# A change to a kernel

A Trainium2 kernel in Tile for eight cores. Each change is traced through the code before it is run; then its result is given, and at the end why.

## The inputs

From the reference program:

~~~python
D_MODEL = 1024
BATCH = 1
SEQ = 256
DEPTH = 1
CHUNK = 64
N_META = 16
META_PAD = CHUNK - N_META
D_MIX = D_MODEL
GLA_HEADS = 4
GLA_VAL = D_MIX // 2
GLA_DV = GLA_VAL // GLA_HEADS
GLA_KEY = GLA_VAL // 2
GLA_DK = GLA_KEY // GLA_HEADS
GLA_GATE_RANK = 16
GLA_TAU = 16.0
SSD_INNER = D_MIX - GLA_VAL
SSD_HEADDIM = 64
SSD_HEADS = SSD_INNER // SSD_HEADDIM
SSD_GROUPS = 2
SSD_HEADS_PER_GROUP = SSD_HEADS // SSD_GROUPS
SSD_STATE = 128
SSD_CONV = 4
SSD_CONV_CH = SSD_INNER + 2 * SSD_GROUPS * SSD_STATE
IN_SPLITS = (GLA_KEY, GLA_KEY, GLA_VAL, GLA_VAL, GLA_GATE_RANK, SSD_INNER, SSD_CONV_CH, SSD_HEADS)
D_IN_PROJ = sum(IN_SPLITS)
N_EXPERTS = 32
TOP_K = 4
D_FF = D_MODEL
SWIGLU_LIMIT = 7.0
SWIGLU_ALPHA = 1.702
MOE_BLOCK = 256
DEEPNORM_ALPHA = (2.0 * DEPTH) ** 0.25
DEEPNORM_BETA = (8.0 * DEPTH) ** -0.25
LN_EPS = 1e-5
RMS_EPS = 1e-6
kernel_name = "hymba_gla_ssd_deepnorm_moe"
~~~

The reference program's inputs, by name, type and shape, before any split over the cores:

~~~text
x: bfloat16 [1, 256, 1024]
meta_tokens: bfloat16 [16, 1024]
ln_in_g: bfloat16 [1024]
ln_in_b: bfloat16 [1024]
w_in: bfloat16 [1, 1024, 3096]
gla_w_a2: bfloat16 [1, 16, 256]
gla_b_a: bfloat16 [1, 256]
gla_norm_g: bfloat16 [1, 512]
ssd_conv_w: bfloat16 [1, 4, 1024]
ssd_conv_b: bfloat16 [1, 1024]
ssd_dt_bias: bfloat16 [1, 8]
ssd_a_log: bfloat16 [1, 8]
ssd_d: bfloat16 [1, 8]
ssd_norm_g: bfloat16 [1, 512]
w_out: bfloat16 [1, 1024, 1024]
ln1_g: bfloat16 [1, 1024]
ln1_b: bfloat16 [1, 1024]
router_w: bfloat16 [1, 1024, 32]
router_b: bfloat16 [1, 32]
moe_w_gate: bfloat16 [1, 32, 1024, 1024]
moe_w_up: bfloat16 [1, 32, 1024, 1024]
moe_b_gate: bfloat16 [1, 32, 1024]
moe_b_up: bfloat16 [1, 32, 1024]
moe_w_down: bfloat16 [1, 32, 1024, 1024]
moe_b_down: bfloat16 [1, 32, 1024]
ln2_g: bfloat16 [1, 1024]
ln2_b: bfloat16 [1, 1024]
~~~

## The kernel

This version passes the check below. Parts that the changes do not touch are left out, as marked.

~~~python
from concourse import mybir, bass
from concourse.kernels.custom_comms.mesh import tile_mesh_allgather_device, tile_mesh_alltoall_device
M8 = ("core_a", "core_b", "hbm")
M4 = ("core_a", "core_b")
CAP = 64
XC = 128
ALPHA = 2.0 ** 0.25
DEPTH = 4
PARTS = ((0, 512, 64), (512, 256, 32), (768, 256, 32))
def input_shard_spec():
    e = (None, M8, None, None)
    b = (None, M8, None)
    return {
        "moe_w_gate": e, "moe_w_up": e, "moe_w_down": e,
        "moe_b_gate": b, "moe_b_up": b, "moe_b_down": b,
        "gla_w_a2": (None, None, M4), "gla_b_a": (None, M4),
        "ssd_dt_bias": (None, M8), "ssd_a_log": (None, M8), "ssd_d": (None, M8),
    }
def kernel(tc, ins, outs):
    nc = tc.nc
    dt = mybir.dt
    bf, f32 = dt.bfloat16, dt.float32
    AF = mybir.ActivationFunctionType
    OP = mybir.AluOpType
    AX = mybir.AxisListType
    RG = [list(range(8))]
    out = outs[0]
    V, A, PE, G = nc.vector, nc.scalar, nc.tensor, nc.gpsimd
# ... lines 29 to 33 left out
    with contextlib.ExitStack() as es:
        cp = es.enter_context(tc.sbuf_pool(name="cp", bufs=1))
# ... lines 36 to 38 left out
        wu = cp.tile([128, 512], bf, name="wu")
        V.memset(wu[:], 0.0)
        eps = cp.tile([128, 2], f32, name="eps")
        V.memset(eps[:, 0:1], 1e-5)
        V.memset(eps[:, 1:2], 1e-6)
        def rstd(o, v, e):
            A.activation(out=o, in_=v, func=AF.Sqrt, bias=e)
            V.reciprocal(out=o, in_=o)
        idb = cp.tile([128, 128], bf, name="idb")
        V.memset(idb[:], 1.0)
        G.affine_select(out=idb[:], in_=idb[:], pattern=[[-1, 128]], compare_op=OP.is_equal, fill=0.0, base=0, channel_multiplier=1)
        onesb = cp.tile([128, 128], bf, name="onesb")
        V.memset(onesb[:], 1.0)
        T = m1.tile([128, 128], f32, name="T")
        V.memset(T[:], 1.0)
        V.memset(T[64:128, 0:64], 0.0)
        G.affine_select(out=T[:], in_=T[:], pattern=[[-1, 128]], compare_op=OP.is_gt, fill=0.0, base=0, channel_multiplier=1)
        T0 = m1.tile([128, 128], f32, name="T0")
        G.affine_select(out=T0[:], in_=T[:], pattern=[[0, 128]], compare_op=OP.is_gt, fill=0.0, base=16, channel_multiplier=-1)
        IND = m1.tile([128, 2, 2], f32, name="IND")
# ... lines 59 to 61 left out
        G.affine_select(out=IND[:, 1, 0:1], in_=IND[:, 0, 0:1], pattern=[[0, 1]], compare_op=OP.is_gt, fill=0.0, base=16, channel_multiplier=-1)
        Ls = cp.tile([128, 128], bf, name="Ls")
        G.affine_select(out=Ls[:], in_=onesb[:], pattern=[[1, 128]], compare_op=OP.is_gt, fill=0.0, base=0, channel_multiplier=-1)
        onesr = m1.tile([128, 272], bf, name="onesr")
        V.memset(onesr[:], 1.0)
        a1 = m1.tile([17, 272], bf, name="a1")
        V.memset(a1[:], 1.0)
        jk0 = cp.tile([128, 2], f32, name="jk0")
        A.activation(out=jk0[:], in_=eps[:], func=AF.Sqrt)
        jkv = cp.tile([128, 8], f32, name="jkv")
# ... lines 72 to 74 left out
        def ps(shape, d, tag, bufs):
            return psA.tile(shape, d, name=f"ps_{tag}", tag=tag, bufs=bufs)
        def warm(n):
            for _ in range(n):
                p = psA.tile([128, 512], f32, name="ps_warm", tag="ms", bufs=2)
                PE.matmul(out=p[:], lhsT=wu[:, 0:128], rhs=wu[:], start=True, stop=True)
        warm(14)
        x = ins["x"][0]
        P0 = cp.tile([16, 128], bf, name="P0")
        P1 = cp.tile([48, 128], bf, name="P1")
        V.memset(P1[:], 0.0)
        xm = m1.tile([16, 1024], bf, name="xm")
        xt = [m1.tile([128, 1024], bf, name=f"xt{t}") for t in range(2)]
        for t in range(2):
            nc.sync.dma_start(out=xt[t][:], in_=x[t * 128:(t + 1) * 128, :])
        A.dma_start(out=xm[:], in_=ins["meta_tokens"][:, :])
        r8 = lambda n: ins[n][:].rearrange("(k p) -> k p", p=128)
        A.dma_start(out=P0[0:8, :], in_=r8("ln_in_g"))
        A.dma_start(out=P0[8:16, :], in_=r8("ln_in_b"))
        win = ins["w_in"][0].rearrange("(k p) c -> p k c", p=128)
        W = m1.tile([128, 8, 658], bf, name="W")
        cA, cK, cQ, cB, cC = 0, 16, 274, 402, 530
        pa, pc = pid // 2, pid // 4
        def wl(col, n, src):
            nc.sync.dma_start(out=W[:, :, col:col + n], in_=win[:, :, src])
        wl(cA, 16, slice(1536, 1552))
        wt = {}
        stream, small = [], []
        def wdma(o, i):
            d = nc.sync.dma_start(out=o, in_=i)
            if len(stream) >= DEPTH:
                tc.add_manual_dep(d.ins, stream[-DEPTH].ins.name, mybir.DependencyInfo(mybir.DependencyClass.Sync, mybir.DependencyReason.DATA), reason="bound the queue")
            stream.append(d)
            if small and len(stream) > 1:
                o, i = small.pop(0)
                nc.sync.dma_start(out=o, in_=i)
        gate0 = wp.tile([128, 8192], bf, name="wgate", tag="w")
# ... lines 112 to 121 left out
        wa = m1.tile([17, 64], bf, name="wa")
        nc.sync.dma_start(out=wa[0:16, :], in_=ins["gla_w_a2"][0])
        nc.sync.dma_start(out=wa[16:17, :], in_=ins["gla_b_a"][:, :])
        sc = cp.tile([128, 3], bf, name="sc")
        for i, n in enumerate(("ssd_dt_bias", "ssd_a_log", "ssd_d")):
            nc.sync.dma_start(out=sc[:, i:i + 1], in_=ins[n][:, :].broadcast_to([128, 1]))
        cw, cb = ins["ssd_conv_w"][0], ins["ssd_conv_b"]
        pcg = pidg // 4
        G.dma_start(out=P1[0:4, 64:128], in_=cw[:, ds(pidg * 64, 64)])
        G.dma_start(out=P1[4:8, :], in_=cw[:, ds(pcg * 128 + 512, 128)])
        G.dma_start(out=P1[8:12, :], in_=cw[:, ds(pcg * 128 + 768, 128)])
        G.dma_start(out=P1[12:13, 64:128], in_=cb[:, ds(pidg * 64, 64)])
        G.dma_start(out=P1[13:14, :], in_=cb[:, ds(pcg * 128 + 512, 128)])
        G.dma_start(out=P1[14:15, :], in_=cb[:, ds(pcg * 128 + 768, 128)])
        G.dma_start(out=P1[16:24, :], in_=ins["ln1_g"][0].rearrange("(k p) -> k p", p=128))
        G.dma_start(out=P1[24:32, :], in_=ins["ln1_b"][0].rearrange("(k p) -> k p", p=128))
        G.dma_start(out=P1[32:40, 0:64], in_=ins["gla_norm_g"][0].rearrange("(r p) -> r p", p=64))
        G.dma_start(out=P1[32:40, 64:128], in_=ins["ssd_norm_g"][0].rearrange("(r p) -> r p", p=64))
        G4 = cp.tile([8, 64], bf, name="G4")
        def wload(n, e):
            first = (n, e) == ("gate", 0)
            t_ = gate0 if first else wp.tile([128, 8192], bf, name=f"w{n}", tag="w")
            tv = t_[:].rearrange("p (k c) -> p k c", k=8)
            v = ins[f"moe_w_{n}"][0, e].rearrange("(k p) c -> p k c", p=128)
            for k in range(1 if first else 0, 8):
                wdma(tv[:, k, :], v[:, k, :])
            wt[n, e] = tv
        def dload(j, e0):
            c0, n, _ = PARTS[j]
            m = 1024 // n
            t_ = wp.tile([128, 8192], bf, name=f"wd{j}", tag="w")
            tv = t_[:].rearrange("p (e k c) -> p e k c", e=m, k=8)
            for e in range(m):
                v = ins["moe_w_down"][0, e0 + e].rearrange("(k p) c -> p k c", p=128)
                for k in range(0, 8, m):
                    wdma(tv[:, e, k:k + m, :], v[:, k:k + m, c0:c0 + n])
                wt["down", j, e0 + e] = tv[:, e]
        Wo = cp.tile([128, 8, 128], bf, name="Wo")
        wo = ins["w_out"][0]
        rwf = cp.tile([128, 8, 32], bf, name="rwf")
        gb8 = cp.tile([128, 2, 8], bf, name="gb8")
        rws = cp.tile([128, 33], bf, name="rws")
        rbb = cp.tile([128, 32], bf, name="rbb")
        Bg = cp.tile([64, 128], bf, name="Bg")
        Bd = cp.tile([128, 1024], bf, name="Bd")
        for i, v in enumerate((ins["ln_in_g"], ins["ln_in_b"], ins["ln1_g"], ins["ln1_b"])):
            v = v[:] if len(v.shape) == 1 else v[0]
            small.append((G4[2 * i:2 * i + 1, :], v[ds(pid * 64, 64)].unsqueeze(0)))
            small.append((G4[2 * i + 1:2 * i + 2, :].rearrange("o (h c) -> o h c", h=2), v[512:1024].rearrange("(h q) -> h q", h=2)[:, ds(pid * 32, 32)].unsqueeze(0)))
        for u in range(2):
            for c0, _, w in PARTS:
                lo = c0 // 8
                small.append((Wo[64 * u:64 * u + 64, :, lo:lo + w], wo[512 * u:512 * u + 512, ds(pid * w + c0, w)].rearrange("(r p) c -> p r c", p=64)))
        small.append((rwf[:], ins["router_w"][0].rearrange("(p k) e -> p k e", k=8)))
        small.append((gb8[:, 0, :], ins["ln1_g"][0].rearrange("(p k) -> p k", k=8)))
        small.append((gb8[:, 1, :], ins["ln1_b"][0].rearrange("(p k) -> p k", k=8)))
        for c0, _, w in PARTS:
            lo = c0 // 8
            small.append((rws[lo:lo + w, 0:32], ins["router_w"][0][ds(pid * w + c0, w), :]))
            small.append((rws[lo:lo + w, 32:33], ins["ln1_g"][0][ds(pid * w + c0, w)].unsqueeze(1)))
        small.append((rbb[:], ins["router_b"][:, :].broadcast_to([128, 32])))
        g2r = cp.tile([2, 1024], bf, name="g2r")
        for i, n in enumerate(("ln2_g", "ln2_b")):
            small.append((g2r[i:i + 1, :], ins[n][:, :]))
        for i, n in enumerate(("moe_b_gate", "moe_b_up")):
            small.append((Bg[32 * i:32 * i + 32, :], ins[n][0].rearrange("e (f p) -> (e f) p", p=128)))
        small.append((Bd[0:4, :], ins["moe_b_down"][0]))
        for e in range(4):
            wload("gate", e)
            wload("up", e)
        pp = ps([128, 16], bf, "tr", 2)
        PE.transpose(out=pp[:], in_=P0[:], identity=idb[0:16, 0:16])
        PT0 = cp.tile([128, 16], f32, name="PT0")
        V.tensor_copy(PT0[:], pp[:])
        GI, BI = 0, 8
        CX, CBI, G1, B1, NG = 0, 12, 16, 24, 32
        hT = m1.tile([128, 8, 272], bf, name="hT")
        mvs = m1.tile([128, 3, 2], f32, name="mvs")
        rsv = m1.tile([128, 3], f32, name="rsv")
        xns = []
        tiles = [(xt[0], 128, 16), (xt[1], 128, 144), (xm, 16, 0)]
        jm = m1.tile([16, 1024], bf, name="xn2")
        ms1 = m1.tile([16, 2], f32, name="ms1")
        A.activation(out=jm[:], in_=xm[:], func=AF.Copy, scale=1.0 / 1024, accum_out=mvs[0:16, 2, 0:1])
        nm0 = m1.tile([16, 1], f32, name="nm0")
        A.mul(out=nm0[:], in_=mvs[0:16, 2, 0:1], mul=-1.0)
        A.activation(out=jm[:], in_=xm[:], func=AF.Square, bias=nm0[:], accum_out=ms1[:, 0:1])
        A.activation(out=rsv[0:16, 2:3], in_=ms1[:, 0:1], func=AF.Sqrt, bias=eps[0:16, 0:1], scale=1.0 / 1024)
        for i in range(2):
            st = m1.tile([128, 2, 6], f32, name=f"st{i}")
            for j in range(2):
                V.bn_stats(out=st[:, j, :], in_=xt[i][:, j * 512:(j + 1) * 512])
            V.bn_aggr(out=mvs[:, i, :], in_=st[:])
            A.activation(out=rsv[:, i:i + 1], in_=mvs[:, i, 1:2], func=AF.Sqrt, bias=eps[:, 0:1])
        trs = [ps([128, 2, 272], bf, "pj", 4) for _ in range(4)]
        for i, (xx, n, c0) in enumerate(tiles):
            V.reciprocal(out=rsv[0:n, i:i + 1], in_=rsv[0:n, i:i + 1])
            xn = jm if i == 2 else m1.tile([n, 1024], bf, name=f"xn{i}")
            V.tensor_scalar(out=xn[:], in0=xx[:], scalar1=mvs[0:n, i, 0:1], scalar2=rsv[0:n, i:i + 1], op0=OP.subtract, op1=OP.mult)
            for k in range(8):
                PE.transpose(out=trs[k // 2][:, k % 2, c0:c0 + n], in_=xn[:, k * 128:(k + 1) * 128], identity=idb[0:n, 0:n])
            warm(2)
        for k in range(8):
            if (k // 2) % 2:
# ... lines 226 to 228 left out
        def proj_cm(lo, m):
            p = ps([128, 272], f32, "pj", 4)
            for k in range(8):
                PE.matmul(out=p[0:m, :], lhsT=W[:, k, lo:lo + m], rhs=hT[:, k, :], start=(k == 0), stop=(k == 7))
            return p
        pa1 = proj_cm(cA, 16)
        V.tensor_copy(a1[0:16, :], pa1[0:16, :])
        pp1 = ps([128, 48], bf, "tr", 2)
        PE.transpose(out=pp1[:], in_=P1[:], identity=idb[0:48, 0:48])
        PT = cp.tile([128, 48], f32, name="PT")
        V.tensor_copy(PT[:], pp1[:])
        PTh = m1.tile([128, 16], f32, name="PTh")
        V.tensor_scalar(out=PTh[:], in0=PT[:, 0:16], scalar1=0.5, scalar2=None, op0=OP.mult)
        diag = m1.tile([128, 15, 128], bf, name="diag")
# ... lines 243 to 246 left out
        for t in range(3):
            p = ps([128, 257], f32, "pj", 4)
            for k in range(8):
                PE.matmul(out=p[:], lhsT=hT[:, k, win_c[t]:win_c[t] + 128], rhs=W[:, k, cK:cK + 257], start=(k == 0), stop=(k == 7))
            tm.append(p)
        pg = ps([128, 3, 64], f32, "ms", 2)
        for t in range(3):
            PE.matmul(out=pg[:, t, :], lhsT=a1[:, win_c[t]:win_c[t] + 128], rhs=wa[:], start=True, stop=True)
        SP_ = m1.tile([128, 3, 65], f32, name="SP_")
        kv = m1.tile([128, 3, 128], bf, name="kv")
        hx = m1.tile([128, 2, 128], f32, name="hx")
# ... lines 258 to 263 left out
        ea = m1.tile([128, 1], f32, name="ea")
# ... lines 265 to 267 left out
        d128 = m1.tile([128, 3, 128], f32, name="d128")
        V.tensor_copy(d128[:], SP_[:, :, 64:65].broadcast_to([128, 3, 128]))
        psf = ps([128, 3, 65], f32, "ms", 2)
        for t in range(3):
            PE.matmul(out=psf[:, t, :], lhsT=(T if t else T0)[:], rhs=SP_[:, t, :], start=True, stop=True)
        ptot = ps([128, 12], f32, "ms", 2)
        for t in range(3):
            ind = IND[:, 0 if t else 1, :]
            PE.matmul(out=ptot[0:64, 2 * t:2 * t + 2], lhsT=SP_[:, t, 0:64], rhs=ind, start=True, stop=True)
            PE.matmul(out=ptot[:, 6 + 2 * t:8 + 2 * t], lhsT=d128[:, t, :], rhs=ind, start=True, stop=True)
        esf = m1.tile([128, 3, 65], f32, name="esf")
        A.activation(out=esf[:, :, 0:64], in_=psf[:, :, 0:64], func=AF.Exp, scale=-1.0 / 16)
        A.activation(out=esf[:, :, 64:65], in_=psf[:, :, 64:65], func=AF.Exp, scale=ea[:])
        etg = m1.tile([64, 6], f32, name="etg")
        A.activation(out=etg[:], in_=ptot[0:64, 0:6], func=AF.Exp, scale=-1.0 / 16)
        ets = m1.tile([128, 6], f32, name="ets")
        A.activation(out=ets[:], in_=ptot[:, 6:12], func=AF.Exp, scale=ea[:])
        kd = m1.tile([128, 3, 64], bf, name="kd")
        V.tensor_tensor(out=kd[:], in0=kv[:, :, 0:64], in1=esf[:, :, 0:64], op=OP.mult)
        wd_ = m1.tile([128, 3], f32, name="wd_")
        V.tensor_tensor(out=wd_[:], in0=SP_[:, :, 64], in1=esf[:, :, 64], op=OP.mult)
        iof = m1.tile([128, XC], f32, name="iof")
        G.iota(iof[:], pattern=[[1, XC]], base=1, channel_multiplier=0, allow_small_or_imprecise_dtypes=True)
        iot = cp.tile([128, XC], bf, name="iot")
        G.tensor_copy(iot[:], iof[:])
        idf = cp.tile([128, 128], f32, name="idf")
        G.tensor_copy(idf[:], idb[:])
        E4 = cp.tile([128, 4, CAP], bf, name="E4")
        G.memset(E4[:], 2.0)
        G.affine_select(out=E4[:], in_=E4[:], pattern=[[-1, 4], [0, CAP]], compare_op=OP.is_equal, fill=0.0, base=0, channel_multiplier=1)
        D8 = cp.tile([8, 8, 64], bf, name="D8")
        G.memset(D8[:], 1.0)
        G.affine_select(out=D8[:], in_=D8[:], pattern=[[-1, 8], [0, 64]], compare_op=OP.is_equal, fill=0.0, base=0, channel_multiplier=1)
        Wos = Wo
        for r in range(8):
            G.tensor_scalar(out=Wos[:, r, :], in0=Wo[:, r, :], scalar1=PT[:, NG + r:NG + r + 1], scalar2=None, op0=OP.mult)
        ups = []
        qT = m1.tile([64, 272], bf, name="qT")
        for g, (lo, nm) in enumerate(((cQ, "x"), (cB, "b"), (cC, "c"))):
            p = proj_cm(lo, 128)
            up = m1.tile([128, 275], bf, name=f"up{nm}")
            V.memset(up[:, 0:3], 0.0)
            if g == 1:
                A.copy(out=up[:, 3:275], in_=p[:])
            else:
                V.tensor_copy(up[:, 3:275], p[:])
            if g == 0:
                V.tensor_scalar(out=qT[:], in0=up[0:64, 3:275], scalar1=0.125, scalar2=None, op0=OP.mult)
            ups.append(up)
        cvs = []
        for g in range(3):
            p = ps([128, 272], f32, "pj", 4)
            for j in range(4):
                PE.matmul(out=p[:], lhsT=diag[:, 4 * g + j, :], rhs=ups[g][:, j:j + 272], start=(j == 0), stop=False)
            PE.matmul(out=p[:], lhsT=diag[:, 12 + g, :], rhs=onesr[:], start=False, stop=True)
            th = m1.tile([128, 272], f32, name=f"th{g}", tag="th", bufs=2)
            A.activation(out=th[:], in_=p[:], func=AF.Tanh)
            cv = m1.tile([128, 272], bf, name=f"cv{g}")
            V.scalar_tensor_tensor(out=cv[:], in0=th[:], scalar=1.0, in1=p[:], op0=OP.add, op1=OP.mult)
            cvs.append(cv)
        thz = m1.tile([128, 2, 128], f32, name="thz")
        A.activation(out=thz[:], in_=hx[:], func=AF.Tanh)
        sl = m1.tile([128, 2, 128], f32, name="sl")
        V.scalar_tensor_tensor(out=sl[:], in0=thz[:], scalar=1.0, in1=hx[:], op0=OP.add, op1=OP.mult)
        gm = m1.tile([8, 8, 64], bf, name="gm")
        G.tensor_tensor(out=gm[:], in0=D8[:], in1=G4[:].unsqueeze(1).broadcast_to([8, 8, 64]), op=OP.mult)
        pgs = ps([128, 512], f32, "ms", 2)
        PE.matmul(out=pgs[:], lhsT=onesb[0:8, :], rhs=gm[:].rearrange("p j c -> p (j c)"), start=True, stop=True)
        gsl = cp.tile([128, 4, 128], f32, name="gsl")
        A.mul(out=gsl[:].rearrange("p j c -> p (j c)"), in_=pgs[:], mul=ALPHA)
        ahs = cp.tile([128, 2, 128], f32, name="ahs")
        for t in range(2):
            for c0, _, w in PARTS:
                G.tensor_scalar(out=ahs[:, t, c0 // 8:c0 // 8 + w], in0=xt[t][:, ds(pidg * w + c0, w)], scalar1=mvs[:, t, 0:1], scalar2=rsv[:, t:t + 1], op0=OP.subtract, op1=OP.mult)
        G.tensor_tensor(out=ahs[:], in0=ahs[:], in1=gsl[:, 0:1, :].broadcast_to([128, 2, 128]), op=OP.mult)
        G.tensor_tensor(out=ahs[:], in0=ahs[:], in1=gsl[:, 1:2, :].broadcast_to([128, 2, 128]), op=OP.add)
        grw = cp.tile([128, 32], f32, name="grw")
        G.tensor_tensor(out=grw[:], in0=rws[:, 0:32], in1=rws[:, 32:33].broadcast_to([128, 32]), op=OP.mult)
        onesf = cp.tile([128, 128], f32, name="onesf")
        G.memset(onesf[:], 1.0)
        grf = cp.tile([128, 8, 64], f32, name="grf")
        for i in range(2):
            G.tensor_tensor(out=grf[:, :, 32 * i:32 * i + 32], in0=rwf[:], in1=gb8[:, i, :].unsqueeze(2).broadcast_to([128, 8, 32]), op=OP.mult)
        ptr = ps([128, 3, 192], bf, "tr", 2)
        for t in range(3):
            PE.transpose(out=ptr[:, t, 0:128], in_=cvs[1][:, win_c[t]:win_c[t] + 128], identity=idb[:])
            PE.transpose(out=ptr[:, t, 128:192], in_=cvs[0][64:128, win_c[t]:win_c[t] + 128], identity=idb[64:128, 64:128])
        btm = m1.tile([128, 3, 128], bf, name="btm")
        A.copy(out=btm[:], in_=ptr[:, :, 0:128])
        xw = m1.tile([128, 3, 64], bf, name="xw")
        for t in range(3):
            V.tensor_scalar(out=xw[:, t, :], in0=ptr[:, t, 128:192], scalar1=wd_[:, t:t + 1], scalar2=None, op0=OP.mult)
        xsD = m1.tile([128, 2, 64], f32, name="xsD")
        V.tensor_scalar(out=xsD[:], in0=ptr[:, 1:3, 128:192], scalar1=sc[:, 2:3], scalar2=None, op0=OP.mult)
        UA = ps([128, 3, 128], f32, "pj", 4)
        UB = ps([128, 2, 128], f32, "pj", 4)
        chunks = [(0, 0, 16, UA, 0), (1, 0, 64, UA, 1), (1, 64, 64, UB, 0), (2, 0, 64, UA, 2), (2, 64, 64, UB, 1)]
        for (t, r0, n, U, s) in chunks:
            PE.matmul(out=U[:, s, 0:64], lhsT=btm[r0:r0 + n, t, :], rhs=xw[r0:r0 + n, t, :], start=True, stop=True)
            PE.matmul(out=U[0:64, s, 64:128], lhsT=kd[r0:r0 + n, t, :], rhs=kv[r0:r0 + n, t, 64:128], start=True, stop=True)
        Ss = m1.tile([128, 5, 64], f32, name="Ss")
        Sg = m1.tile([64, 5, 64], f32, name="Sg")
        Ssb = m1.tile([128, 5, 64], bf, name="Ssb")
        Sgb = m1.tile([64, 5, 64], bf, name="Sgb")
        Y = ps([128, 2, 128], f32, "ms", 2)
        V.tensor_copy(Ss[:, 0, :], UA[:, 0, 0:64])
        V.tensor_copy(Sg[:, 0, :], UA[0:64, 0, 64:128])
        for c in range(1, 5):
# ... lines 376 to 378 left out
            V.scalar_tensor_tensor(out=Sg[:, c, :], in0=Sg[:, c - 1, :], scalar=etg[:, ti:ti + 1], in1=U[0:64, s, 64:128], op0=OP.mult, op1=OP.add)
            A.copy(out=Ssb[:, c, :], in_=Ss[:, c, :])
            A.copy(out=Sgb[:, c, :], in_=Sg[:, c, :])
            tok = 16 + (c - 1) * 64
            PE.matmul(out=Y[r0:r0 + 64, t - 1, 64:128], lhsT=cvs[2][:, tok:tok + 64], rhs=Ssb[:, c, :], start=True, stop=True)
            PE.matmul(out=Y[r0:r0 + 64, t - 1, 0:64], lhsT=qT[:, tok:tok + 64], rhs=Sgb[:, c, :], start=True, stop=True)
        y1 = m1.tile([128, 2, 64], f32, name="y1")
        V.tensor_tensor(out=y1[:], in0=Y[:, :, 64:128], in1=xsD[:], op=OP.add)
        V.tensor_tensor(out=y1[:], in0=y1[:], in1=sl[:, :, 64:128], op=OP.mult)
        mix = m1.tile([128, 2, 128], bf, name="mix")
        V.tensor_tensor(out=mix[:, :, 0:64], in0=Y[:, :, 0:64], in1=sl[:, :, 0:64], op=OP.mult)
        ss = m1.tile([128, 2, 2], f32, name="ss")
        jk = m1.tile([128, 64], f32, name="jk")
        for t in range(2):
            A.activation(out=jk[:], in_=Y[:, t, 0:64], func=AF.Square, scale=128 ** -0.5, accum_out=ss[:, t, 0:1])
            A.activation(out=jk[:], in_=y1[:, t, :], func=AF.Square, scale=256 ** -0.5, accum_out=ss[:, t, 1:2])
        A.copy(out=mix[:, :, 64:128], in_=y1[:])
        pm = ps([128, 256], bf, "tr", 2)
        for t in range(2):
            pm_i = PE.transpose(out=pm[:, t * 128:(t + 1) * 128], in_=mix[:, t, :], identity=idb[:])
        pay1 = m1.tile([128, 132], f32, name="pay1")
        pv_i = V.tensor_copy(pay1[:, 0:128].bitcast(bf), pm[:])
        pa_i = A.copy(out=pay1[:, 128:132], in_=ss[:].rearrange("p t w -> p (t w)"))
        A1 = cp.tile([128, 8, 132], f32, name="A1")
        tile_mesh_allgather_device(tc, A1[:], pay1[:], "R p f -> S p R f", replica_groups=RG)
        with tc.issue_after(pv_i.ins), tc.issue_after(pa_i.ins), tc.issue_after(pm_i.ins):
            jk2 = cp.tile([128, 4], f32, name="jk2")
            A.activation(out=jk2[:], in_=ss[:].rearrange("p t w -> p (t w)"), func=AF.Sqrt)
            warm(8)
        m1_cm.__exit__(None, None, None)
        mp = es.enter_context(tc.sbuf_pool(name="mp", bufs=1, reuse_waits="tile"))
        m2_cm = tc.sbuf_pool(name="m2", bufs=1, reuse_waits="tile")
        m2 = m2_cm.__enter__()
        A1b = A1[:].bitcast(bf)
        ssA = A1[:, :, 128:132]
        rr = m2.tile([128, 2, 6], f32, name="rr")
# ... lines 415 to 418 left out
        rstd(rr[:], rr[:], eps[:, 1:2])
        PSs = ps([128, 2, 2, 128], f32, "ms", 2)
        z1 = mp.tile([128, 2, 128], f32, name="z1")
        PGs = [ps([128, 4, 128], f32, "pj", 4) for _ in range(2)]
        for t in range(2):
            for r in range(8):
                h, u, g, v = r // 2, r % 2, r // 4, r % 4
                PE.matmul(out=PGs[t][:, h, :], lhsT=A1b[0:64, r, t * 128:(t + 1) * 128], rhs=Wos[0:64, r, :], start=(u == 0), stop=(u == 1))
                PSs_i = PE.matmul(out=PSs[:, t, g, :], lhsT=A1b[64:128, r, t * 128:(t + 1) * 128], rhs=Wos[64:128, r, :], start=(v == 0), stop=(v == 3))
        with tc.issue_after(PSs_i.ins):
            pgb = ps([128, 64], f32, "pj", 4)
            for k in range(8):
                PE.matmul(out=pgb[:], lhsT=onesf[:], rhs=grf[:, k, :], start=(k == 0), stop=(k == 7))
            GB = cp.tile([128, 2, 32], f32, name="GB")
            A.copy(out=GB[:].rearrange("p i e -> p (i e)"), in_=pgb[:])
            warm(4)
        def zs(t, h):
            return PGs[t][:, h, :] if h < 4 else PSs[:, t, h - 4, :]
        pay2 = m2.tile([128, 76], f32, name="pay2")
        zt = m2.tile([128, 3, 128], f32, name="zt")
        for h in range(3):
            A.mul(out=zt[:, h, :], in_=zs(1, h), mul=rr[:, 1, h:h + 1])
        for h in range(2):
            G.tensor_tensor(out=zt[:, 0, :], in0=zt[:, 0, :], in1=zt[:, h + 1, :], op=OP.add)
        zc = m2.tile([128, 2, 128], f32, name="zc")
# ... lines 444 to 456 left out
        pay2z = m2.tile([128, 128], f32, name="pay2z")
        G.tensor_copy(pay2z[:].bitcast(bf), z1[:].rearrange("p t c -> p (t c)"))
        A2z = m2.tile([128, 8, 128], f32, name="A2z")
        tile_mesh_allgather_device(tc, A2z[:], pay2z[:], "R p f -> S p R f", replica_groups=RG, stream="z")
        z1T = m2.tile([128, 256], f32, name="z1T")
        pl = ps([128, 64], f32, "ms", 2)
        for t in range(2):
            pz = ps([128, 128], f32, "tr", 2)
            PE.transpose(out=pz[:], in_=z1[:, t, :], identity=idf[:])
            A.copy(out=z1T[:, t * 128:(t + 1) * 128], in_=pz[:])
        for t in range(2):
            PE.matmul(out=pl[:, 32 * t:32 * t + 32], lhsT=z1T[:, t * 128:(t + 1) * 128], rhs=grw[:], start=True, stop=True)
        pl_i = V.tensor_copy(pay2[:, 12:76], pl[:])
        A2 = m2.tile([128, 8, 76], f32, name="A2")
        tile_mesh_allgather_device(tc, A2[:], pay2[:], "R p f -> S p R f", replica_groups=RG, stream="l")
        with tc.issue_after(pl_i.ins):
            V.tensor_tensor(out=GB[:, 1, :], in0=GB[:, 1, :], in1=rbb[:], op=OP.add)
            ptb = ps([128, 64], bf, "tr", 2)
            PE.transpose(out=ptb[:], in_=Bg[:], identity=idb[0:64, 0:64])
            BT = mp.tile([128, 64], f32, name="BT")
            A.copy(out=BT[:], in_=ptb[:])
            g2 = mp.tile([128, 2, 1024], bf, name="g2")
            for i in range(2):
                for j in range(2):
                    p = ps([128, 512], f32, "pj", 4)
                    PE.matmul(out=p[:], lhsT=E4[0:2, i, 0:1].broadcast_to([2, 128]), rhs=g2r[:, 512 * j:512 * j + 512], start=True, stop=True)
                    A.mul(out=g2[:, i, 512 * j:512 * j + 512], in_=p[:], mul=0.5)
            warm(14)
            fb = mp.tile([128, 2, 1024], bf, name="fb")
            G.memset(fb[:], 0.0)
        A2b = A2z[:].bitcast(bf)
        mv1 = mp.tile([128, 2, 2], f32, name="mv1")
        for t in range(2):
            ag_i = V.bn_aggr(out=mv1[:, t, :], in_=A2[:, :, 6 * t:6 * t + 6])
        rs1 = mp.tile([128, 2], f32, name="rs1")
        rstd(rs1[:], mv1[:, :, 1], eps[:, 0:1])
        nm1 = m2.tile([128, 2], f32, name="nm1")
        with tc.issue_after(ag_i.ins):
            V.tensor_scalar(out=nm1[:], in0=mv1[:, :, 0], scalar1=-1.0, scalar2=None, op0=OP.mult)
        Lsum = m2.tile([128, 64], f32, name="Lsum")
        with tc.issue_after(ag_i.ins):
            warm(8)
            V.tensor_reduce(out=Lsum[:], in_=A2[:, :, 12:76].rearrange("p r e -> p e r"), axis=AX.X, op=OP.add)
        nb1 = m2.tile([128, 2], f32, name="nb1")
        V.tensor_tensor(out=nb1[:], in0=nm1[:], in1=rs1[:], op=OP.mult)
        xh = mp.tile([128, 2, 1024], bf, name="xh")
# ... lines 503 to 505 left out
        lg = mp.tile([128, 2, 32], f32, name="lg")
        mx = mp.tile([128, 2, 8], f32, name="mx")
        nmx = mp.tile([128, 2], f32, name="nmx")
        ex = mp.tile([128, 2, 32], f32, name="ex")
        em = mp.tile([128, 2, 32], f32, name="em")
        mk = mp.tile([128, 2, 32], f32, name="mk")
        sm = mp.tile([128, 2], f32, name="sm")
        for t in range(2):
            V.scalar_tensor_tensor(out=lg[:, t, :], in0=GB[:, 0, :], scalar=nm1[:, t:t + 1], in1=Lsum[:, 32 * t:32 * t + 32], op0=OP.mult, op1=OP.add)
            V.scalar_tensor_tensor(out=lg[:, t, :], in0=lg[:, t, :], scalar=rs1[:, t:t + 1], in1=GB[:, 1, :], op0=OP.mult, op1=OP.add)
            V.max(out=mx[:, t, :], in_=lg[:, t, :])
        m4 = m2.tile([128, 2, 4], bf, name="m4")
        for t in range(2):
            V.tensor_scalar(out=m4[:, t, :], in0=lg[:, t, ds(pidv * 4, 4)], scalar1=mx[:, t, 3:4], scalar2=None, op0=OP.is_ge)
        pps = ps([128, 3, 4], f32, "ms", 2)
        PE.matmul(out=pps[:, 0, :], lhsT=Ls[:], rhs=m4[:, 0, :], start=True, stop=True)
        PE.matmul(out=pps[:, 1, :], lhsT=onesb[:], rhs=m4[:, 0, :], start=True, stop=False)
        PE.matmul(out=pps[:, 1, :], lhsT=Ls[:], rhs=m4[:, 1, :], start=False, stop=True)
        for t in range(2):
            PE.matmul(out=pps[:, 2, :], lhsT=onesb[:], rhs=m4[:, t, :], start=(t == 0), stop=(t == 1))
        pos = mp.tile([128, 2, 4], f32, name="pos")
        V.scalar_tensor_tensor(out=pos[:], in0=pps[:, 0:2, :], scalar=1.0, in1=m4[:], op0=OP.add, op1=OP.mult)
        S = mp.tile([128, 2, 4, CAP], bf, name="S")
        XT = mp.tile([128, 8, 4, CAP], bf, name="XT")
        for t in range(2):
            s_i = V.tensor_tensor(out=S[:, t], in0=iot[:, 0:CAP].unsqueeze(1).broadcast_to([128, 4, CAP]), in1=pos[:, t, :].unsqueeze(2).broadcast_to([128, 4, CAP]), op=OP.is_equal)
        cmx = m2.tile([128, 1], f32, name="cmx")
        V.tensor_reduce(out=cmx[:], in_=pps[:, 2, :], axis=AX.X, op=OP.max)
        cmi = mp.tile([128, 5], dt.int32, name="cmi")
        V.tensor_copy(cmi[:, 0:1], cmx[:])
        V.tensor_copy(cmi[:, 1:5], pps[:, 2, :])
        def evict(dst, src, D, on_act):
            if on_act:
                return A.activation(out=dst, in_=src, func=AF.Identity, bias=PT[:, B1 + D:B1 + D + 1], scale=PT[:, G1 + D:G1 + D + 1])
            return V.tensor_scalar(out=dst, in0=src, scalar1=PT[:, G1 + D:G1 + D + 1], scalar2=PT[:, B1 + D:B1 + D + 1], op0=OP.mult, op1=OP.add)
        for d in range(8):
            px = ps([128, 4 * CAP], f32, "pj", 4)
            for t in range(2):
                PE.matmul(out=px[:], lhsT=xh[:, t, d * 128:(d + 1) * 128], rhs=S[:, t].rearrange("p e c -> p (e c)"), start=(t == 0), stop=(t == 1))
# ... lines 545 to 549 left out
        def swiglu(pool, shape, pg, pu, hid, e, f0):
            def bias(i):
                c = 32 * i + 8 * e + f0
                return BT[:, c:c + shape[1]].unsqueeze(2).broadcast_to(shape)
            av = pool.tile(shape, f32, name="av")
            V.scalar_tensor_tensor(out=av[:], in0=pg[:], scalar=1.0, in1=bias(0), op0=OP.mult, op1=OP.add)
            V.tensor_scalar(out=av[:], in0=av[:], scalar1=7.0, scalar2=None, op0=OP.min)
            th = pool.tile(shape, f32, name="th_")
            A.activation(out=th[:], in_=av[:], func=AF.Tanh, scale=0.851)
            uv = pool.tile(shape, f32, name="uv")
# ... lines 560 to 563 left out
        def spill(fx, e, off):
            px2 = fx.tile([128, 2], f32, name="px2")
            V.tensor_scalar(out=px2[:], in0=pos[:, :, e], scalar1=float(off), scalar2=None, op0=OP.subtract)
            Sx = fx.tile([128, 2, XC], bf, name="Sx")
            SGx = fx.tile([128, 2, XC], bf, name="SGx")
            GTx = fx.tile([128, 2, 128], bf, name="GTx")
            ptx = psB.tile([128, 2, 128], bf, name="fptg", tag="py", bufs=2)
# ... lines 571 to 575 left out
            XTx = fx.tile([128, 8, XC], bf, name="XTx")
            for d in range(8):
                px = psB.tile([128, XC], f32, name="fpx", tag="py", bufs=2)
# ... lines 579 to 581 left out
            hx_ = fx.tile([128, 8, XC], bf, name="hidx")
            for h in range(2):
                pr = []
                for i, n in enumerate(("gate", "up")):
                    p = psB.tile([128, 4, XC], f32, name=f"fp{i}", tag=f"pgu{i}")
                    for q in range(2):
                        w_ = fx.tile([128, 8, 256], bf, name="fw", bufs=2)
                        G.dma_start(out=w_[:], in_=ins[f"moe_w_{n}"][0, e].rearrange("(k p) c -> p k c", p=128)[:, :, 512 * h + 256 * q:512 * h + 256 * q + 256])
                        for f in range(2):
                            for k in range(8):
                                PE.matmul(out=p[:, 2 * q + f, :], lhsT=w_[:, k, f * 128:(f + 1) * 128], rhs=XTx[:, k, :], start=(k == 0), stop=(k == 7))
                    pr.append(p)
                swiglu(fx, [128, 4, XC], pr[0], pr[1], hx_[:, 4 * h:4 * h + 4, :], e, 4 * h)
            for h in range(2):
                py = psB.tile([128, 512], f32, name="fpy", tag="pgu0")
                for q in range(2):
                    w_ = fx.tile([128, 4, 512], bf, name="fwd", tag="fw", bufs=2)
                    G.dma_start(out=w_[:], in_=ins["moe_w_down"][0, e].rearrange("(k p) c -> p k c", p=128)[:, 4 * q:4 * q + 4, 512 * h:512 * h + 512])
                    for f in range(4):
                        PE.matmul(out=py[:], lhsT=hx_[:, 4 * q + f, :], rhs=w_[:, f, :], start=(q == 0 and f == 0), stop=(q == 1 and f == 3))
                yb = fx.tile([128, 512], bf, name="fyb")
                V.tensor_copy(yb[:], py[:])
                for t in range(2):
                    pc_ = psB.tile([128, 512], f32, name="fpc", tag="py", bufs=2)
                    PE.matmul(out=pc_[:], lhsT=GTx[:, t, :], rhs=yb[:], start=True, stop=True)
                    fv = fb[:, t, 512 * h:512 * h + 512]
                    V.tensor_tensor(out=fv, in0=pc_[:], in1=fv, op=OP.add)
        ep = es.enter_context(tc.sbuf_pool(name="ep", bufs=1, reuse_waits="tile"))
        psB = es.enter_context(tc.psum_pool(name="psB", bufs=1, reuse_waits="tile"))
        acc = [[psB.tile([128, PARTS[j][1]], f32, name=f"acc{j}{t}") for t in range(2)] for j in range(2)]
        g4 = mp.tile([128, 2, 4], f32, name="g4")
        GT = mp.tile([128, 4, 2, 128], bf, name="GT")
        SG = mp.tile([128, 4, 2, 2, CAP], bf, name="SG")
        ah1 = mp.tile([128, 2, 128], f32, name="ah1")
        G4T = mp.tile([4, 2, 128], bf, name="G4T")
        g4b = mp.tile([128, 2, 4], bf, name="g4b")
        def gates():
# ... lines 619 to 629 left out
            V.tensor_copy(g4[:], em[:, :, ds(pidv * 4, 4)])
            V.tensor_tensor(out=g4[:], in0=g4[:], in1=sm[:].unsqueeze(2).broadcast_to([128, 2, 4]), op=OP.mult)
            V.tensor_scalar(out=g4b[:], in0=g4[:], scalar1=2.0, scalar2=None, op0=OP.mult)
            ptf = psB.tile([4, 2, 128], bf, name="ptf", tag="py", bufs=2)
            for t in range(2):
                PE.transpose(out=ptf[:, t, :], in_=g4b[:, t, :], identity=idb[:])
            A.copy(out=G4T[:], in_=ptf[:])
            ptg = psB.tile([128, 8, 128], bf, name="ptg", tag="py", bufs=2)
            for e in range(4):
                for t in range(2):
                    V.tensor_scalar(out=SG[:, e, t], in0=S[:, t, e, :].unsqueeze(1).broadcast_to([128, 2, CAP]), scalar1=g4[:, t, e:e + 1], scalar2=None, op0=OP.mult)
                    PE.transpose(out=ptg[:, 2 * e + t, :], in_=SG[:, e, t].rearrange("p u c -> p (u c)"), identity=idb[:])
            A.copy(out=GT[:].rearrange("p e t c -> p (e t) c"), in_=ptg[:])
            for t in range(2):
                G.tensor_scalar(out=ah1[:, t, :], in0=z1[:, t, :], scalar1=mv1[:, t, 0:1], scalar2=rs1[:, t:t + 1], op0=OP.subtract, op1=OP.mult)
            G.tensor_tensor(out=ah1[:], in0=ah1[:], in1=gsl[:, 2:3, :].broadcast_to([128, 2, 128]), op=OP.mult)
            G.tensor_tensor(out=ah1[:], in0=ah1[:], in1=gsl[:, 3:4, :].broadcast_to([128, 2, 128]), op=OP.add)
        hids = [ep.tile([128, 8, CAP], bf, name=f"hid{e}") for e in range(4)]
        sw_cm = tc.sbuf_pool(name="sw", bufs=1, reuse_waits="tile")
        sw = sw_cm.__enter__()
        todo = [(0, 0), (0, 2), (1, 0), (2, 0)]
        for e in range(4):
            pr = []
            for i, n in enumerate(("gate", "up")):
                p = psB.tile([128, 8, CAP], f32, name=f"pgu{i}")
                for k in range(8):
                    for f in range(8):
                        PE.matmul(out=p[:, f, :], lhsT=wt[n, e][:, k, f * 128:(f + 1) * 128], rhs=XT[:, k, e, :], start=(k == 0 and f == 0), stop=(f == 7 and k == 7))
                pr.append(p)
                if e < 2:
                    dload(*todo.pop(0))
# ... lines 661 to 664 left out
        def cs(j):
            return slice(PARTS[j][0], PARTS[j][0] + PARTS[j][1])
        def begin(j):
            for t in range(2):
                PE.matmul(out=acc[j][t][:], lhsT=G4T[:, t, :], rhs=Bd[0:4, cs(j)], start=True, stop=False)
        def spilled(j):
            for t in range(2):
                PE.matmul(out=acc[j][t][:], lhsT=idb[:], rhs=fb[:, t, cs(j)], start=False, stop=False)
# ... lines 673 to 686 left out
        z2 = tp.tile([128, 2, 128], f32, name="z2")
        ag = []
        def down(j, e):
            w = wt["down", j, e]
            n = PARTS[j][1]
            yb = tp.tile([128, n], bf, name="yb", bufs=2)
            py = []
            for i in range(n // 256):
                own = (i, e % 2) if j == 0 else (e // 2, e % 2)
                if own[1]:
                    py.append(psB.tile([128, 256], f32, name="pyh", tag=f"pgu{own[0]}"))
                else:
                    py.append(psB.tile([128, 256], f32, name="pyh", tag="py", bufs=2))
# ... lines 700 to 703 left out
            for i in range(n // 256):
                if (i if j == 0 else e) % 2:
                    A.copy(out=yb[:, 256 * i:256 * i + 256], in_=py[i][:])
                else:
                    V.tensor_copy(yb[:, 256 * i:256 * i + 256], py[i][:])
            def combine():
                for t in range(2):
                    PE.matmul(out=acc[j][t][:], lhsT=GT[:, e, t, :], rhs=yb[:], start=False, stop=(e == 3))
            return combine
        def exchange(j):
            w = PARTS[j][2]
            pay3 = tp.tile([128, 8, 2, w], bf, name=f"pay3{j}")
            A.copy(out=pay3[:, :, 0, :], in_=acc[j][0][:].rearrange("p (r c) -> p r c", r=8))
            V.tensor_copy(pay3[:, :, 1, :], acc[j][1][:].rearrange("p (r c) -> p r c", r=8))
            A3 = tp.tile([128, 8, 2 * w], bf, name=f"A3{j}")
            tile_mesh_alltoall_device(tc, A3[:], pay3[:].rearrange("p r t c -> p r (t c)"), replica_groups=RG, stream=(None, "l", "z")[j])
            return A3
        def residual(j, A3):
            w = PARTS[j][2]
            lo = PARTS[j][0] // 8
            pf = psB.tile([128, 2, w], f32, name="pf", tag="pgu0")
# ... lines 725 to 729 left out
            pay = tp.tile([128, n], f32, name=f"pay4{j}")
# ... lines 731 to 734 left out
            A4 = tp.tile([128, 8, n], f32, name=f"A4{j}")
# ... lines 736 to 738 left out
        def downs(j, es_, c):
            for e in es_:
                n = down(j, e)
                if c:
                    c()
                c = n
            return c
        downs(0, range(4), None)()
        A3 = exchange(0)
        for j in (1, 2):
            if j == 2:
                acc.append([psB.tile([128, 256], f32, name=f"acc2{t}", tag=f"acc0{t}") for t in range(2)])
# ... lines 751 to 757 left out
        jk3 = tp.tile([128, 2], f32, name="jk3")
        A.activation(out=jk3[:], in_=hids[3][:, 7, 0:2], func=AF.Sqrt, scale=0.0)
        for _ in range(10):
            p = psB.tile([128, 512], f32, name="pwm", tag="py", bufs=2)
            PE.matmul(out=p[:], lhsT=wu[:, 0:128], rhs=wu[:], start=True, stop=True)
        pf_i = residual(2, A3)
        with tc.issue_after(pf_i.ins):
            for _ in range(14):
                p = psB.tile([128, 512], f32, name="pwm", tag="py", bufs=2)
                PE.matmul(out=p[:], lhsT=wu[:, 0:128], rhs=wu[:], start=True, stop=True)
        def zin(j, t):
            w = PARTS[j][2]
            return ag[j][:, :, 0:w].bitcast(bf)[:, :, t * w:(t + 1) * w]
        def zv(x, j):
            return x[:, cs(j)].rearrange("p (r c) -> p r c", r=8)
        zg = tp.tile([128, 1024], bf, name="zg")
        nbo = tp.tile([128, 2], bf, name="nbo")
        V.memset(nbo[:], 1.0)
        mv4 = tp.tile([128, 2, 2], f32, name="mv4")
        rs4 = tp.tile([128, 2], f32, name="rs4")
# ... lines 778 to 783 left out
        dg = tp.tile([128, 128], bf, name="dg")
        V.tensor_scalar(out=dg[:], in0=idb[:], scalar1=rs4[:, 1:2], scalar2=None, op0=OP.mult)
        ptn = psB.tile([2, 128], bf, name="ptn", tag="py", bufs=2)
        PE.transpose(out=ptn[:], in_=nbo[:], identity=idb[:])
        nT = tp.tile([2, 128], bf, name="nT")
        A.copy(out=nT[:], in_=ptn[:])
        zo = tp.tile([128, 2, 1024], bf, name="zo")
        for h in range(2):
            c_ = slice(512 * h, 512 * h + 512)
            p = psB.tile([128, 512], f32, name="pzo", tag=f"pgu{h}")
# ... lines 794 to 806 left out
~~~

## The check

Each version is built for the chip and then run in the instruction-level simulator with its race detector on. The run must end, and the outputs must be finite and agree with the reference within bounds. A version can fail by a data race, a semaphore race, a deadlock, NaN or inf, wrong values, a read of memory that it has not written, or a refusal by the build. The simulator fills memory that was never written with NaN and refuses most reads of bytes that still belong to an earlier tile. Tile gives a tile its slot at its first write; tiles of one tag take their slots in the order in which the code first writes them, while other ready work may be reordered; a deadlock over slots is found when the kernel is built. The race detector takes semaphore waits and drains, with what follows from them, as order. Queue order serves between TensorE's matmuls and transposes, except in the row-tile case below; on another engine it does not order a compute instruction's write after an earlier compute instruction's read, whatever the distance. It also counts as data races, when nothing orders them, two engines on one PSUM bank and 32-partition quadrant, reads included; two matmuls from different row tiles of one tiling mode into one bank and quadrant; and two Pool instructions in which different Q7 cores both read or both write the same 16 partitions, the cores being counted from each operand's start partition. A wait on an engine's compute instruction covers its earlier compute instructions. Most reads of SBUF or PSUM bytes last written under another tensor's name are refused, padding included.

## Change 1, to the kernel above

~~~diff
--- before.py
+++ after.py
@@ -164,25 +164,25 @@
         rbb = cp.tile([128, 32], bf, name="rbb")
         Bg = cp.tile([64, 128], bf, name="Bg")
         Bd = cp.tile([128, 1024], bf, name="Bd")
+        small.append((rwf[:], ins["router_w"][0].rearrange("(p k) e -> p k e", k=8)))
+        small.append((gb8[:, 0, :], ins["ln1_g"][0].rearrange("(p k) -> p k", k=8)))
+        small.append((gb8[:, 1, :], ins["ln1_b"][0].rearrange("(p k) -> p k", k=8)))
         for i, v in enumerate((ins["ln_in_g"], ins["ln_in_b"], ins["ln1_g"], ins["ln1_b"])):
             v = v[:] if len(v.shape) == 1 else v[0]
             small.append((G4[2 * i:2 * i + 1, :], v[ds(pid * 64, 64)].unsqueeze(0)))
             small.append((G4[2 * i + 1:2 * i + 2, :].rearrange("o (h c) -> o h c", h=2), v[512:1024].rearrange("(h q) -> h q", h=2)[:, ds(pid * 32, 32)].unsqueeze(0)))
+        g2r = cp.tile([2, 1024], bf, name="g2r")
+        for i, n in enumerate(("ln2_g", "ln2_b")):
+            small.append((g2r[i:i + 1, :], ins[n][:, :]))
         for u in range(2):
             for c0, _, w in PARTS:
                 lo = c0 // 8
                 small.append((Wo[64 * u:64 * u + 64, :, lo:lo + w], wo[512 * u:512 * u + 512, ds(pid * w + c0, w)].rearrange("(r p) c -> p r c", p=64)))
-        small.append((rwf[:], ins["router_w"][0].rearrange("(p k) e -> p k e", k=8)))
-        small.append((gb8[:, 0, :], ins["ln1_g"][0].rearrange("(p k) -> p k", k=8)))
-        small.append((gb8[:, 1, :], ins["ln1_b"][0].rearrange("(p k) -> p k", k=8)))
         for c0, _, w in PARTS:
             lo = c0 // 8
             small.append((rws[lo:lo + w, 0:32], ins["router_w"][0][ds(pid * w + c0, w), :]))
             small.append((rws[lo:lo + w, 32:33], ins["ln1_g"][0][ds(pid * w + c0, w)].unsqueeze(1)))
         small.append((rbb[:], ins["router_b"][:, :].broadcast_to([128, 32])))
-        g2r = cp.tile([2, 1024], bf, name="g2r")
-        for i, n in enumerate(("ln2_g", "ln2_b")):
-            small.append((g2r[i:i + 1, :], ins[n][:, :]))
         for i, n in enumerate(("moe_b_gate", "moe_b_up")):
             small.append((Bg[32 * i:32 * i + 32, :], ins[n][0].rearrange("e (f p) -> (e f) p", p=128)))
         small.append((Bd[0:4, :], ins["moe_b_down"][0]))
@@ -217,6 +217,7 @@
         for i, (xx, n, c0) in enumerate(tiles):
             V.reciprocal(out=rsv[0:n, i:i + 1], in_=rsv[0:n, i:i + 1])
             xn = jm if i == 2 else m1.tile([n, 1024], bf, name=f"xn{i}")
+            xns.append(xn)
             V.tensor_scalar(out=xn[:], in0=xx[:], scalar1=mvs[0:n, i, 0:1], scalar2=rsv[0:n, i:i + 1], op0=OP.subtract, op1=OP.mult)
             for k in range(8):
                 PE.transpose(out=trs[k // 2][:, k % 2, c0:c0 + n], in_=xn[:, k * 128:(k + 1) * 128], identity=idb[0:n, 0:n])
@@ -298,6 +299,12 @@
         D8 = cp.tile([8, 8, 64], bf, name="D8")
         G.memset(D8[:], 1.0)
         G.affine_select(out=D8[:], in_=D8[:], pattern=[[-1, 8], [0, 64]], compare_op=OP.is_equal, fill=0.0, base=0, channel_multiplier=1)
+        grf = xns[0][:].bitcast(f32).rearrange("p (k c) -> p k c", k=8)
+        for i in range(2):
+            G.tensor_tensor(out=grf[:, :, 32 * i:32 * i + 32], in0=rwf[:], in1=gb8[:, i, :].unsqueeze(2).broadcast_to([128, 8, 32]), op=OP.mult)
+        grh = xns[1][:].rearrange("p (i k c) -> p i k c", i=2, k=8)
+        G.tensor_copy(grh[:, 0], grf)
+        G.tensor_tensor(out=grh[:, 1], in0=grf, in1=grh[:, 0], op=OP.subtract)
         Wos = Wo
         for r in range(8):
             G.tensor_scalar(out=Wos[:, r, :], in0=Wo[:, r, :], scalar1=PT[:, NG + r:NG + r + 1], scalar2=None, op0=OP.mult)
@@ -343,15 +350,11 @@
         G.tensor_tensor(out=ahs[:], in0=ahs[:], in1=gsl[:, 1:2, :].broadcast_to([128, 2, 128]), op=OP.add)
         grw = cp.tile([128, 32], f32, name="grw")
         G.tensor_tensor(out=grw[:], in0=rws[:, 0:32], in1=rws[:, 32:33].broadcast_to([128, 32]), op=OP.mult)
-        onesf = cp.tile([128, 128], f32, name="onesf")
-        G.memset(onesf[:], 1.0)
-        grf = cp.tile([128, 8, 64], f32, name="grf")
-        for i in range(2):
-            G.tensor_tensor(out=grf[:, :, 32 * i:32 * i + 32], in0=rwf[:], in1=gb8[:, i, :].unsqueeze(2).broadcast_to([128, 8, 32]), op=OP.mult)
         ptr = ps([128, 3, 192], bf, "tr", 2)
         for t in range(3):
             PE.transpose(out=ptr[:, t, 0:128], in_=cvs[1][:, win_c[t]:win_c[t] + 128], identity=idb[:])
             PE.transpose(out=ptr[:, t, 128:192], in_=cvs[0][64:128, win_c[t]:win_c[t] + 128], identity=idb[64:128, 64:128])
+        warm(3)
         btm = m1.tile([128, 3, 128], bf, name="btm")
         A.copy(out=btm[:], in_=ptr[:, :, 0:128])
         xw = m1.tile([128, 3, 64], bf, name="xw")
@@ -365,6 +368,7 @@
         for (t, r0, n, U, s) in chunks:
             PE.matmul(out=U[:, s, 0:64], lhsT=btm[r0:r0 + n, t, :], rhs=xw[r0:r0 + n, t, :], start=True, stop=True)
             PE.matmul(out=U[0:64, s, 64:128], lhsT=kd[r0:r0 + n, t, :], rhs=kv[r0:r0 + n, t, 64:128], start=True, stop=True)
+        warm(3)
         Ss = m1.tile([128, 5, 64], f32, name="Ss")
         Sg = m1.tile([64, 5, 64], f32, name="Sg")
         Ssb = m1.tile([128, 5, 64], bf, name="Ssb")
@@ -381,7 +385,14 @@
             A.copy(out=Sgb[:, c, :], in_=Sg[:, c, :])
             tok = 16 + (c - 1) * 64
             PE.matmul(out=Y[r0:r0 + 64, t - 1, 64:128], lhsT=cvs[2][:, tok:tok + 64], rhs=Ssb[:, c, :], start=True, stop=True)
+            if c < 4:
+                warm(1)
             PE.matmul(out=Y[r0:r0 + 64, t - 1, 0:64], lhsT=qT[:, tok:tok + 64], rhs=Sgb[:, c, :], start=True, stop=True)
+        pgb = ps([128, 64], f32, "tr", 2)
+        for i in range(2):
+            for k in range(8):
+                PE.matmul(out=pgb[:], lhsT=onesb[:], rhs=grh[:, i, k, :], start=(i == 0 and k == 0), stop=(i == 1 and k == 7))
+        GB = cp.tile([128, 2, 32], f32, name="GB")
         y1 = m1.tile([128, 2, 64], f32, name="y1")
         V.tensor_tensor(out=y1[:], in0=Y[:, :, 64:128], in1=xsD[:], op=OP.add)
         V.tensor_tensor(out=y1[:], in0=y1[:], in1=sl[:, :, 64:128], op=OP.mult)
@@ -404,7 +415,14 @@
         with tc.issue_after(pv_i.ins), tc.issue_after(pa_i.ins), tc.issue_after(pm_i.ins):
             jk2 = cp.tile([128, 4], f32, name="jk2")
             A.activation(out=jk2[:], in_=ss[:].rearrange("p t w -> p (t w)"), func=AF.Sqrt)
-            warm(8)
+            A.copy(out=GB[:].rearrange("p i e -> p (i e)"), in_=pgb[:])
+            g2 = cp.tile([128, 2, 1024], bf, name="g2")
+            for i in range(2):
+                for j in range(2):
+                    p = ps([128, 512], f32, "pj", 4)
+                    PE.matmul(out=p[:], lhsT=E4[0:2, i, 0:1].broadcast_to([2, 128]), rhs=g2r[:, 512 * j:512 * j + 512], start=True, stop=True)
+                    A.mul(out=g2[:, i, 512 * j:512 * j + 512], in_=p[:], mul=0.5)
+            warm(4)
         m1_cm.__exit__(None, None, None)
         mp = es.enter_context(tc.sbuf_pool(name="mp", bufs=1, reuse_waits="tile"))
         m2_cm = tc.sbuf_pool(name="m2", bufs=1, reuse_waits="tile")
@@ -426,12 +444,7 @@
                 PE.matmul(out=PGs[t][:, h, :], lhsT=A1b[0:64, r, t * 128:(t + 1) * 128], rhs=Wos[0:64, r, :], start=(u == 0), stop=(u == 1))
                 PSs_i = PE.matmul(out=PSs[:, t, g, :], lhsT=A1b[64:128, r, t * 128:(t + 1) * 128], rhs=Wos[64:128, r, :], start=(v == 0), stop=(v == 3))
         with tc.issue_after(PSs_i.ins):
-            pgb = ps([128, 64], f32, "pj", 4)
-            for k in range(8):
-                PE.matmul(out=pgb[:], lhsT=onesf[:], rhs=grf[:, k, :], start=(k == 0), stop=(k == 7))
-            GB = cp.tile([128, 2, 32], f32, name="GB")
-            A.copy(out=GB[:].rearrange("p i e -> p (i e)"), in_=pgb[:])
-            warm(4)
+            warm(6)
         def zs(t, h):
             return PGs[t][:, h, :] if h < 4 else PSs[:, t, h - 4, :]
         pay2 = m2.tile([128, 76], f32, name="pay2")
@@ -475,13 +488,7 @@
             PE.transpose(out=ptb[:], in_=Bg[:], identity=idb[0:64, 0:64])
             BT = mp.tile([128, 64], f32, name="BT")
             A.copy(out=BT[:], in_=ptb[:])
-            g2 = mp.tile([128, 2, 1024], bf, name="g2")
-            for i in range(2):
-                for j in range(2):
-                    p = ps([128, 512], f32, "pj", 4)
-                    PE.matmul(out=p[:], lhsT=E4[0:2, i, 0:1].broadcast_to([2, 128]), rhs=g2r[:, 512 * j:512 * j + 512], start=True, stop=True)
-                    A.mul(out=g2[:, i, 512 * j:512 * j + 512], in_=p[:], mul=0.5)
-            warm(14)
+            warm(20)
             fb = mp.tile([128, 2, 1024], bf, name="fb")
             G.memset(fb[:], 0.0)
         A2b = A2z[:].bitcast(bf)
~~~

### Trace

**Step 1. The hunks in order.**
- `small` list: `rwf`/`gb8` move to the front, `g2r` moves up; the entries are only reordered.
- `xns.append(xn)`: stores handles; no instruction.
- New Pool block: `grf` is an f32 view of `xns[0]`, `grh` a view of `xns[1]`; four Pool instructions.
- `onesf` and the cp tile `grf` are removed; `warm(3)` added (tag `ms`).
- `warm(3)` after the U matmuls, `warm(1)` in the Y loop for c = 1..3.
- `pgb` moves to tag `tr`, 16 bf16 matmuls; `GB` allocated earlier.
- After the first gather: `GB` copy, `g2` (now in `cp`) through tag `pj`, `warm(4)`.
- After PSs: old `pgb` block replaced by `warm(6)`.
- The later `g2` block is removed; `warm(20)`.

**Step 2. Small DMAs.** The count is 8 (G4) + 6 (Wo) + 3 + 6 (rws) + 1 + 2 + 2 + 1 = 29 both before and after. `wdma` pops one entry per call once the stream has two entries. The gate and up loads make at least 63 calls, so all 29 go out. `g2r = cp.tile([2, 1024]...` now stands before its first append. `rwf` and `gb8` are entries 1 to 3 and `g2r` entries 12 and 13. The sync queue waits on stream DMAs, and these loads do not depend on the new Pool block.

**Step 3. Is the reuse of xn0 and xn1 the right memory?** `tiles` is (xt0, xt1, xm), so `xns[0]` is xn0 and `xns[1]` is xn1, each [128, 1024] bf16 or 2048 B. The f32 view has 512 elements = 8 × 64. Trip i=0 writes columns 0..31 of each k and i=1 writes 32..63, so all 512 are written under the name xn0. `grh` is 2 × 8 × 64 = 1024 bf16; `grh[:, 0]` is written by `tensor_copy` and `grh[:, 1]` by the subtract. Earlier readers are the PE transposes `in_=xn[:, k * 128:(k + 1) * 128]`; Tile's access history orders the overwrite after them, because the tile is the same. No byte is read before it is written.

**Step 4. Are the Pool instructions legal and ordered?** All operands are SBUF, so Pool's lack of a PSUM port does not matter. Every operand starts at partition 0 and spans 128, so core k keeps partitions 16k to 16k+15. The Trainium skill's GPSIMD page warns that consecutive Pool instructions are not a barrier between cores; here no core reads another core's partitions, and Tile supplies same-tile dependencies. The subtract takes f32 and bf16 inputs and gives bf16; the shapes agree at [128, 8, 64].

**Step 5. Does the split keep the value?** hi = bf16(grf) and lo = bf16(grf − hi), so the residual is around 2^-17 relative. The products with `onesb` add in fp32 PSUM. `start=(i == 0 and k == 0)` occurs once and `stop` at i=1, k=7, with 14 matmuls between. The result is the same column sum as with `onesf`, replicated over 128 partitions. The `GB` layout i·32+e is unchanged.

**Step 6. Tag `tr`, two slots.** First writes run pp, pp1, ptr, pgb, pm, pz (twice), ptb. Taking slots alternately: ptr 0, pgb 1, pm 0, pz 1. pm needs ptr's readers (`btm`, `xw`, `xsD`), which come before and do not depend on pm. pz needs the `GB` copy, which is traced before it and only queues behind `pa_i`; `pa_i` does not need pz. There is no cycle.

**Step 7. Tag `ms`, two slots, with Y live across warm(1).** Does a warm tile demand Y's slot? Y is first written at c=1 and stays live until `y1`, `mix` and the Square reads. The warm tile at c=1 takes the other slot and has no reader, so its slot frees after its matmul. The c=2 and c=3 warms can take that same free slot, since Tile allocates slots from a free pool. Were the slots handed out strictly in turn, the c=2 warm would need Y's slot; it has no consumer, and the remaining Y matmuls (already-slotted work) may be scheduled ahead of it. Neither reading forces a cycle, though this is the least comfortable tag.

**Step 8. Tag `pj`, four slots.** UA and UB are released after the state loop. The four `p` tiles of g2 follow, each with its `A.mul` reader traced directly behind it, then PGs. The edges to `pm_i` on PE and `pa_i` on ScalarE point backwards. Each bank is evacuated before reuse, so the K=2 matmuls meet no earlier row tile or reader in flight. Inputs: `E4` comes from Pool well before, `g2r` from step 2.

**Step 9. Bank conflicts.** pj 4 + ms 2 + tr 2 = 8 banks, unchanged. pgb and warm tiles have their own padded banks, so `first_mm` in them cannot clear Y's bits. The K=128 and K=64 pattern inside Y is unchanged.

**Step 10. Space.** cp gains g2 (4096 B) and loses onesf (512 B) and grf (2048 B): +1536 B while m1 is open. With printed tiles padded to 32 B, cp is about 24032 B and m1 about 56064 B. If wp holds eight 16384 B tiles (131072 B), the total is 211168 B against about 208 KiB. The pool lines are left out, so no total can be formed; it is tight, not shown to overflow. In the later phase cp + mp falls by 2560 B.

**Step 11. Lifetimes and removed waits.** `grh` is last read by the pgb matmuls before `m1_cm.__exit__`; later pools reuse m1 bytes under Tile's tracking. `GB` is in cp, copied before `GB[:, 1, :]` adds `rbb`. `g2` keeps its name and shape for later readers, and cp outlives them. The removed blocks carried no explicit wait that another access used.

**Step 12. Forecast.** No certain fault was found. The riskiest new access is the f32 overwrite of xn0, closed by `xns.append(xn)` handing over the same tile, so Tile orders it after the transposes. The remaining doubts are the SBUF margin and the `ms` slots under Y. A pass is expected.

Verdict before the run: it passes the check (chance of passing: 77 in 100).

### Result

The version passed the check.

## Why change 1 passed

A near version produced NaN or inf:

~~~text
concourse.bass_interp.WorkerFailure: Worker process crashed during simulation: 2 (exit code 1), 3 (exit code 1), 7 (exit code 1)
Worker 2 raised bass_rust.NonfiniteError: pay2_819 has 128 nonfinite elements, 1.3157894736842104%
(The other workers' errors are in this exception's `raised`, and on stderr.)
~~~

From that version to this one:

~~~diff
--- before.py
+++ after.py
@@ -218,4 +218,5 @@
             V.reciprocal(out=rsv[0:n, i:i + 1], in_=rsv[0:n, i:i + 1])
             xn = jm if i == 2 else m1.tile([n, 1024], bf, name=f"xn{i}")
+            xns.append(xn)
             V.tensor_scalar(out=xn[:], in0=xx[:], scalar1=mvs[0:n, i, 0:1], scalar2=rsv[0:n, i:i + 1], op0=OP.subtract, op1=OP.mult)
             for k in range(8):
@@ -299,8 +300,8 @@
         G.memset(D8[:], 1.0)
         G.affine_select(out=D8[:], in_=D8[:], pattern=[[-1, 8], [0, 64]], compare_op=OP.is_equal, fill=0.0, base=0, channel_multiplier=1)
-        grf = xt[0][:].bitcast(f32).rearrange("p (k c) -> p k c", k=8)
+        grf = xns[0][:].bitcast(f32).rearrange("p (k c) -> p k c", k=8)
         for i in range(2):
             G.tensor_tensor(out=grf[:, :, 32 * i:32 * i + 32], in0=rwf[:], in1=gb8[:, i, :].unsqueeze(2).broadcast_to([128, 8, 32]), op=OP.mult)
-        grh = xt[1][:].rearrange("p (i k c) -> p i k c", i=2, k=8)
+        grh = xns[1][:].rearrange("p (i k c) -> p i k c", i=2, k=8)
         G.tensor_copy(grh[:, 0], grf)
         G.tensor_tensor(out=grh[:, 1], in0=grf, in1=grh[:, 0], op=OP.subtract)
~~~

The version holds because its scratch views lie in tiles that are finished with. `xns.append(xn)` supplies xn0 and xn1. Their printed readers are the PE transposes, which come earlier in the code, so Tile orders the overwrite after them. No later printed line reads them except through `grf` and `grh`.

The near version put the same views into `xt[0]` and `xt[1]`. `xt` has a later reader: the `ahs` loop, with `in0=xt[t][:, ds(pidg * w + c0, w)]`. Tile orders conflicting accesses to one tile in program order, so this is not a race: the read simply gets router products instead of x.

In `xt[0]` the f32 words are then read as bf16. Half of those elements are low mantissa bits, whose exponents can be huge. `xt[1]` holds ordinary bf16 numbers, which are wrong but finite.

`ahs` is x's normalised residual term. Its path through `z1` into `pay2` is partly left out. The message names `pay2` with 128 bad elements. [128, 76] has 9728, so that is 1.3158%, which equals one column over all 128 partitions. An overflowing statistic of the first token tile is the likely reading.

On a chip. No chip run of this version is shown, and a pass in the simulator leaves that open.

The trace in hindsight. The forecast was right. Step 3 decided it, by checking that the views are whole, written first and ordered after the transposes. It asked only about earlier readers and did not search for later reads of the reused tiles, which is the question the near version failed on; no later read of xn0 or xn1 is printed.

Recounted: 29 small DMAs, 16 `pgb` matmuls, 8 banks and 211168 B all agree.

The result settles the open doubts of steps 7 and 10: the `ms` slots under `Y` do not deadlock, and the SBUF space fits. Step 10 rested on left-out pool lines with a guessed `wp` size.

To carry over. When a change reuses an existing tile as scratch, search the code below the new write for every later read of that tile's old contents; Tile orders such a read after the overwrite but does not bring the old values back.
